# A change to a kernel

A Trainium2 kernel in raw Bass. Each change is traced through the code before it is run; then its result is given, and at the end why.

## The inputs

From the reference program:

~~~python
D_MODEL = 1024
BATCH = 1
SEQ = 256
DEPTH = 1
ATTN_HEADS = 8
HEAD_DIM = 64
ATTN_WIDTH = ATTN_HEADS * HEAD_DIM
Q_BLOCK = 128
POOL_WINDOWS = (2, 4, 8, 16)
POOL_GROUPS = len(POOL_WINDOWS)
POOL_WIDTH = D_MODEL - ATTN_WIDTH
POOL_GROUP_DIM = POOL_WIDTH // POOL_GROUPS
IN_WIDTH = 3 * ATTN_WIDTH + ATTN_HEADS + POOL_WIDTH
N_EXPERT_GROUPS = 4
EXPERTS_PER_GROUP = 8
TOP_K_EXPERT = 2
D_EXPERT = 256
N_MOD = 6
EPS = 1e-6
NEG_INF = -1e30
FGATE_BIAS_INIT = 3.0
CHUNK = 64
SB_HEADS = 8
SB_HEAD_DIM = 64
SB_WIDTH = SB_HEADS * SB_HEAD_DIM
HG_HEADS = 4
HG_HEAD_DIM = 128
HG_WIDTH = HG_HEADS * HG_HEAD_DIM
N_BRANCH = 2
D_FF = 4 * D_MODEL
IN_COLS = 3 * SB_WIDTH + 4 * HG_WIDTH + N_BRANCH * D_MODEL
_drawn_inputs = setup_inputs
def setup_inputs(seed=0):
    out = dict(first_inputs(seed))
    for name, value in second_inputs(seed + 1).items():
        if name != "x":
            out[name + "_2"] = value
    return out
def setup_inputs(seed=0):
    import zlib
    import numpy as np
    out = dict(_drawn_inputs(seed))
    spreads = {}
    factors = {'norm_mix_g': 6.121,
     'norm_ffn_g': 4.22,
     'b_fgate': 47.405,
     'b_router_group': 8.0,
     'b_router_expert': 8.0,
     'b_gate_2': 6.14,
     'lb_logits_2': 3.237,
     'hg_norm_g_2': 3.585}
    for name, (base, spread) in spreads.items():
        noise = np.random.default_rng([zlib.crc32(name.encode()), seed]).standard_normal(out[name].shape)
        drawn = base * np.exp(spread * noise) if base else spread * noise
        out[name] = __import__('jax').numpy.asarray(drawn.astype(out[name].dtype))
    for name, factor in factors.items():
        out[name] = (out[name] * factor).astype(out[name].dtype)
    return out
~~~

## The kernel

This version passes the check below. Parts that the changes do not touch are left out, as marked.

~~~python
import concourse.bass as bass
from concourse import mybir
from contextlib import ExitStack, contextmanager
# ... lines 4 to 16 stand in the diff
    p = np.arange(128)[:, None]
    f = np.arange(128)[None, :]
# ... lines 19 to 22 left out
    t["o32"] = np.full((128, 128), 1.0 / 32)
    t["ones"] = np.ones((128, 128))
# ... lines 25 to 33 stand in the diff
    for l in range(7):
        h = 1 << l
# ... lines 36 to 38 left out
    return np.ascontiguousarray(np.concatenate([np.asarray(t[n], np.float32) for n, _ in CONSTS], 1))
# ... lines 40 to 51 left out
        self.sem, self.n = sem, 0
# ... lines 53 to 57 left out
    def last(self):
        return self.sem, self.n
class Uncounted:
    def then_inc(self, sem, n):
        return self
# ... lines 63 to 76 left out
def flat(x):
    return x.rearrange("p a b -> p (a b)")
def build(nc, a, out):
    fp, fr, i32 = mybir.dt.float32, mybir.dt.float32r, mybir.dt.int32
    ACT, ALU, AX = mybir.ActivationFunctionType, mybir.AluOpType, mybir.AxisListType
    root = ExitStack()
    with root:
        def tensors(ctx):
            return lambda name, shape, dt=fp: ctx.enter_context(nc.sbuf_tensor(name, shape, dt))
# ... lines 86 to 93 stand in the diff
        wlo = [tensors(halves)(f"wlo{i}", [128, 2048], fr) for i in range(NS)]
        halves.close()
        raw += [sb(f"raw{NR + i}", [128, 2048]) for i in range(2 * NS)]
        cst = sb("cst", [128, NCONST])
        C, o_ = {}, 0
        for name, n in CONSTS:
            C[name] = cst[:, o_:o_ + n]
            o_ += n
# ... lines 102 to 109 stand in the diff
        cact = sb("cact", [128, 8])
        gcol = sb("gcol", [128, 4, 8])
# ... lines 112 to 114 left out
        ss = sb("ss", [128, 2])
        rs = sb("rs", [128, 2])
# ... lines 117 to 123 stand in the diff
        xn = t1("xn", [128, 2, 1024])
        bfg = t1("bfg", [128, 8])
# ... lines 126 to 144 left out
        acc = [t1(f"acc{i}", [128, 512]) for i in range(3)]
# ... lines 146 to 148 left out
        t2 = tensors(p2)
        big = t2("big", [128, 2, 32])
        OH = [t2(f"OH{i}", [128, 2, 32]) for i in range(2)]
        MK = t2("MK", [128, 2, 32])
        RK = t2("RK", [128, 2, 32])
        CN = t2("CN", [128, 32])
        r4 = [t2(f"r4{i}", [128, 2, 4]) for i in range(2)]
        r8 = [t2(f"r8{i}", [128, 2, 8]) for i in range(4)]
        r2 = [t2(f"r2{i}", [128, 2]) for i in range(6)]
        flagf = t2("flagf", [128, 1])
        RL = t2("RL", [128, 2, 36])
        ym = t2("ym", [128, 2, 1024])
# ... lines 161 to 163 left out
        t2a = tensors(p2a)
        WR = t2a("WR", [128, 8, 36])
        RB = t2a("RB", [128, 36])
        G = [t2a(f"G{i}", [128, 8, 256]) for i in range(2)]
        aT = [XT[:, i, :] for i in range(2)]
# ... lines 169 to 183 stand in the diff
        AT1 = XT[:, 0:2, 128:192]
        WT1 = ym[0:64, 1, 256:512]
# ... lines 186 to 190 left out
        Y = flat(gates[:, :, :]).rearrange("p (k t d) -> p k t d", k=2, t=2)
        xn2 = ta("xn2", [128, 2, 1024])
# ... lines 193 to 231 left out
        pieces = []
# ... lines 233 to 241 left out
        pieces += ada_block(4) + ada_block(5)
        pieces += [("w", w_out, b, k) for k in (1, 0) for b in range(2)]
# ... lines 244 to 254 stand in the diff
        for b in range(2):
            pieces += [("w", a["w_o_hg_2"], b, 0)]
# ... lines 257 to 266 left out
        split_no = {}
        for i in range(NP):
# ... lines 269 to 280 stand in the diff
            slot.append(k)
            in_slot[k] = i
        def low_on_pool(i):
            j = split_no[i]
# ... lines 285 to 297 stand in the diff
        steps = []
        def counter(name):
            steps.append(Steps(sem(name)))
# ... lines 301 to 305 left out
        moe_pe, moe_act, moe_dve = counter("moe_pe"), counter("moe_act"), counter("moe_dve")
        rt_dve = counter("rt_dve")
        x_pe, x_act, x_dve = counter("x_pe"), counter("x_act"), counter("x_dve")
        hyb_pe, hyb_act, hyb_dve, hyb_pool = counter("hyb_pe"), counter("hyb_act"), counter("hyb_dve"), counter("hyb_pool")
        ff_pe, ff_act, ff_dve = counter("ff_pe"), counter("ff_act"), counter("ff_dve")
        counting = [True]
        def at(name):
            if counting[0]:
                return Steps.count.get(name, (hi_made.sem, 1))
            return Steps.count[name]
        def landed(i):
# ... lines 317 to 324 stand in the diff
            def __init__(self, ids):
                self.ids, self.k = ids, 0
            def take(self, e, name):
                k = self.ids[self.k % len(self.ids)]
                self.k += 1
                if k in holder:
                    e.wait_ge(*at(("read", holder[k])))
                holder[k] = name
                bank_of[name] = k
                return ps[k]
        def bank(name):
            return ps[bank_of.get(name, 0)]
        def mm(e, o, l, r, start, stop):
            return e.matmul(o, l, r, start=start, stop=stop, skip_group_check=True)
# ... lines 339 to 342 left out
        def turn(e, o, x, p=128):
            return e.transpose(o, x, C["ident"][0:p, 0:p])
        def b3(x, n):
            return x.rearrange("p (a b) -> p a b", b=1).broadcast_to([128, x.shape[1], n])
        def row2(x):
            return x.rearrange("p (a b) -> p a b", a=1).broadcast_to([128, 2, x.shape[1]])
        def sp_load(e, upto):
            while cur["sp"] < min(upto, NP):
                i = cur["sp"]
                cur["sp"] += 1
                kind, w, b, k = pieces[i]
                r = ring[slot[i]]
                if earlier[i] is not None:
# ... lines 356 to 362 stand in the diff
        def sp_small(e, name, dst, src):
            e.dma_start(dst, src).then_inc(small[name], 16)
        def act_pieces(e, upto):
            while cur["act"] < upto:
                i = cur["act"]
                cur["act"] += 1
                kind, w, b, k = pieces[i]
# ... lines 370 to 400 left out
        def dve_pieces(e, upto):
            while cur["dve"] < upto:
                i = cur["dve"]
                cur["dve"] += 1
                kind, w, b, k = pieces[i]
                r = ring[slot[i]]
                if kind == "w" and not low_on_pool(i):
                    low_part(e, i, lo_dve)
                if kind == "ada" and k == 1 and b not in (0, 4):
                    dve_ada(e, b - 1)
# ... lines 411 to 416 left out
                e.tensor_tensor(d, d, p[:, :], ALU.add).then_inc(*mix_dve(("read", ("ada", b)), ("mod", b)))
# ... lines 418 to 438 left out
        def pe_ada(e, banks, b):
# ... lines 440 to 443 left out
            if b in (4, 5, 10, 11):
                mm(e, p[:, :], C["o32"], s[:, :], True, True).then_inc(*mix_pe(("ada_sum", b), ("accread", b)))
            else:
                for q in range(3):
                    mm(e, p[:, q:q + 1], s[:, 128 * q:128 * q + 128], C["o32"][:, 0:1], q == 0, False)
                mm(e, p[:, 3:4], s[:, 384:512], C["o32"][:, 0:1], False, True).then_inc(
                    *mix_pe(("ada_sum", b), ("accread", b)))
        def act_stat(e, t, ready, steps_, name):
            e.wait_ge(*ready)
            e.activation(flat(XT[:, 4 * t:4 * t + 4, :]), X[:, t, :], ACT.Square, accum_out=ss[:, t:t + 1]).then_inc(*steps_())
            e.wait_ge(*steps_.last())
            e.activation(rs[:, t:t + 1], ss[:, t:t + 1], ACT.Ln, bias=C["eps"], scale=1.0 / D).then_inc(*steps_())
            e.wait_ge(*steps_.last())
            e.activation(rs[:, t:t + 1], rs[:, t:t + 1], ACT.Exp, scale=-0.5).then_inc(*steps_((name, "rs", t)))
        def dve_scale(e, t, dst, steps_, name):
            e.wait_ge(*at((name, "rs", t)))
            e.tensor_scalar(dst[:, t, :], X[:, t, :], rs[:, t:t + 1], None, ALU.mult).then_inc(*steps_((name, "xn", t)))
# ... lines 461 to 468 left out
        def dve_columns(e, acols, bcols, steps_, name, parts=True):
# ... lines 470 to 486 left out
            e.tensor_tensor(XL[:, sl, :], XT[:, sl, :], XH[:, sl, :], ALU.subtract).then_inc(*steps_((name, "ready", q)))
# ... lines 488 to 492 left out
        def feature_major(e, banks, j, xname, steps_, name, between=None):
# ... lines 494 to 508 left out
        def token_major(e, banks, j, xname, steps_, name, between=None):
# ... lines 510 to 643 left out
            e.tensor_scalar(FF[:, :, 24:32], pf, -1.0, None, ALU.mult).then_inc(*mix_dve(("read", "cum"), "FF"))
# ... lines 645 to 685 left out
                    e.tensor_tensor(d, p[:, :], GTM[:, cs], ALU.mult).then_inc(*mix_dve(("read", ("mixed_out", t, b))))
# ... lines 687 to 707 left out
            e.tensor_copy(pT[b][:, :], p[:, 0:384]).then_inc(*mix_dve(("read", ("pt", h)), ("pT", h)))
# ... lines 709 to 827 left out
        def pe_mix_part(e, b, t, kb, j, first):
# ... lines 829 to 831 left out
            for c in range(4):
                e.wait_ge(*at(("cat", 4 * kb + c)))
                w = slice(512 * c, 512 * c + 512)
                i = mm3(e, ps[4 + 2 * b + t][:, :], (XH[:, 4 * kb + c, x], XL[:, 4 * kb + c, x]), (h[:, w], l[:, w]),
# ... lines 836 to 857 stand in the diff
                act_stat(e, t, at(("x1", t, 1)), moe_act, "n2")
# ... lines 859 to 864 left out
            e.activation(r4[1][:, :, :], r4[1][:, :, :], ACT.Exp).then_inc(*moe_act("lg_exp"))
            e.wait_ge(*at("ev_diff"))
            e.activation(r2[4][:, :], r2[4][:, :], ACT.Exp).then_inc(*moe_act("ev_exp"))
# ... lines 868 to 891 stand in the diff
            if g >= 2:
                e.wait_ge(*at(("gu", 2 * (g - 2) + 1)))
            for c in (2 * q, 2 * q + 1):
                e.activation(G[g % 2][:, c, :], p[:, 256 * (c % 2):256 * (c % 2) + 256], ACT.Identity, bias=BF[:, c:c + 1],
                             scale=AF[:, c:c + 1]).then_inc(*moe_act(*[("read", ("g", g, q)), ("G", g, q)] if c % 2 else []))
# ... lines 897 to 900 left out
        def dve_moe(e):
# ... lines 902 to 913 left out
            e.tensor_tensor(XNL[:, :, :], ym[:, :, :], XNH[:, :, :], ALU.subtract).then_inc(*rt_dve("xnl"))
# ... lines 915 to 922 stand in the diff
                    e.wait_ge(*at(("act_turned", y - 1)))
# ... lines 924 to 934 stand in the diff
                        e.wait_ge(*at(("act_turned", y - 2)))
# ... lines 936 to 943 stand in the diff
                e.wait_ge(*step.last())
                e.tensor_reduce(mx_[:, :], src, AX.X, ALU.max).then_inc(*step())
                e.wait_ge(*step.last())
                e.tensor_tensor(hot[:, :, :], src, b3(mx_[:, :], n), ALU.is_equal).then_inc(*step())
                e.wait_ge(*step.last())
                e.tensor_tensor(hot[:, :, :], hot[:, :, :], row2(C["desc"][:, 8 - n:8]), ALU.mult).then_inc(*step())
# ... lines 950 to 983 left out
            e.tensor_copy(CN[:, :], p[:, 64:96]).then_inc(*step(("read", "rank")))
# ... lines 985 to 990 left out
            e.tensor_tensor(r2[4][:, :], r2[2][:, :], r2[1][:, :], ALU.subtract).then_inc(*step("ev_diff"))
        def dve_pick(e, g):
            if g >= 2:
# ... lines 994 to 1017 stand in the diff
            e.tensor_reduce(r2[3][:, :], r4[1][:, :, :], AX.X, ALU.add).then_inc(*step())
            e.wait_ge(*step.last())
            e.reciprocal(r2[3][:, :], r2[3][:, :]).then_inc(*step())
            e.wait_ge(*at("ev_exp"))
            e.tensor_scalar(r2[0][:, :], r2[4][:, :], 1.0, None, ALU.add).then_inc(*step())
            e.wait_ge(*step.last())
            e.reciprocal(r2[0][:, :], r2[0][:, :]).then_inc(*step())
            e.wait_ge(*step.last())
            e.tensor_tensor(wgt[:, 0, :], r2[0][:, :], r2[3][:, :], ALU.mult).then_inc(*step())
            e.wait_ge(*step.last())
            e.tensor_tensor(wgt[:, 1, :], wgt[:, 0, :], r2[4][:, :], ALU.mult).then_inc(*step())
            e.wait_ge(*step.last())
# ... lines 1030 to 1038 stand in the diff
            pe_ada(e, banks, 11)
            p = banks.take(e, "route")
            e.wait_ge(*loaded("wr"))
            for c in range(8):
                e.wait_ge(*at(("n2", "T", c // 2)))
# ... lines 1044 to 1050 stand in the diff
            mm(e, p[:, 32:64], C["su"], MK[:, 1, :], False, True)
# ... lines 1052 to 1086 stand in the diff
            e.wait_ge(*at("xnh"))
            e.wait_ge(*at("xnl"))
            for c in (2 * q, 2 * q + 1):
                o = p[:, 256 * (c % 2):256 * (c % 2) + 256]
                cs = slice(128 * c, 128 * c + 128)
                mm(e, o, XNH[:, 0, cs], SS[g % 2][:, 0, :], True, False)
                mm(e, o, XNH[:, 1, cs], SS[g % 2][:, 1, :], False, False)
                mm(e, o, XNL[:, 0, cs], SS[g % 2][:, 0, :], False, False)
# ... lines 1095 to 1119 stand in the diff
            e.sem_clear(x_go[name])
        def overflow(e, name, body, steps_):
# ... lines 1122 to 1134 left out
        def sp_overflow(e):
            e.wait_ge(*at("flag"))
            f = e.value_load(flag[0:1, 0:1], min_val=0, max_val=1)
            with e.If(f > 0):
                for r_ in range(NE + 1):
                    e.wait_ge(x_met, len(x_go))
                    e.sem_clear(x_met)
                    for s_ in (x_pe.sem, x_act.sem, x_dve.sem, x_landed):
                        e.sem_clear(s_)
# ... lines 1144 to 1157 stand in the diff
                    e.tensor_scalar(W1[:, t, :], C["iota1"], M1[:, t, 0:1], OH[0][:, t, 0:1], ALU.is_equal, ALU.mult).then_inc(
                        *x_dve(("x", "picked", r)))
                e.wait_ge(*at(("x", "gathered", r)))
# ... lines 1161 to 1163 left out
                e.wait_ge(*at(("x", "silu", r)))
                e.tensor_tensor(A1, S1, ps[1][0:64, 256:512].rearrange("p (a b) -> p a b", a=4), ALU.mult).then_inc(
                    *x_dve(("x", "act", r)))
# ... lines 1167 to 1185 stand in the diff
                e.tensor_copy(x_[:, :, 0:31], RK[:, :, 0:31]).then_inc(*x_dve())
                e.wait_ge(*x_dve.last())
# ... lines 1188 to 1191 left out
        def pe_extra(e):
            for r in ROUNDS:
                e.wait_ge(*at(("x", "picked", r)))
                for c in range(8):
                    o, cs = ps[0][:, 64 * c:64 * c + 64], slice(128 * c, 128 * c + 128)
                    mm(e, o, XNH[:, 0, cs], XS[:, 0, :], True, False)
                    mm(e, o, XNH[:, 1, cs], XS[:, 1, :], False, False)
                    mm(e, o, XNL[:, 0, cs], XS[:, 0, :], False, False)
# ... lines 1200 to 1248 stand in the diff
            pool_pieces(e, 148)
            pool_decays(e, 2)
# ... lines 1251 to 1253 left out
        def pool_decays(e, hd):
# ... lines 1255 to 1277 left out
            e.tensor_scalar(e7[:, 1, :], bc[:, 1, :], -1.0, T[1], ALU.mult, ALU.add).then_inc(*hyb_pool())
            e.wait_ge(*hyb_pool.last())
            e.tensor_scalar(e7[:, 0, :], e6[:, 0, :], T[1], None, ALU.add).then_inc(*hyb_pool(("decays", hd)))
# ... lines 1281 to 1299 stand in the diff
            act_pieces(e, 136)
# ... lines 1301 to 1406 left out
        def act_gate(e, base, q):
# ... lines 1408 to 1413 left out
            for n in (2 * q, 2 * q + 1):
                o = 256 * (n % 2)
                e.activation(gates[:, base + n, :], bank(("gate", base, q))[:, o:o + 256], ACT.Identity,
                             bias=nbg[:, base + n:base + n + 1]).then_inc(
                    *hyb_act(*[("read", ("gate", base, q))] if n % 2 else []))
        def act_sigmoids(e, o):
# ... lines 1420 to 1422 left out
            e.activation(g, g, ACT.Sigmoid).then_inc(*hyb_act(("sig", o)))
            e.preload_act_table_set("natural_log_exp_and_others")
# ... lines 1425 to 1453 stand in the diff
            e.wait_ge(*loaded("lb"))
# ... lines 1455 to 1488 left out
                e.tensor_tensor_scan(tmpA[:, 256 * h:256 * h + 256], C["reset"], hgb[:, h, :], 0.0, ALU.mult, ALU.add).then_inc(
                    *hyb_dve("b"))
# ... lines 1491 to 1535 left out
                    e.tensor_tensor(d, d, row2(C["st01"]), ALU.mult).then_inc(*hyb_dve(("z_soft", i)))
# ... lines 1537 to 1836 left out
        for engine in (tensor_engine, scalar_engine, vector_engine, pool_engine, sync_engine):
# ... lines 1838 to 1859 left out
    gu = _np.concatenate([x["w_expert_gate"][0], x["w_expert_up"][0]], -1).reshape(32, 8, 128, 512)
    dn = x["w_expert_down"][0].reshape(32, 2, 128, 1024)
    w_exp = _np.concatenate([gu.transpose(0, 2, 1, 3).reshape(32, 128, 4096),
                             dn.transpose(0, 2, 1, 3).reshape(32, 128, 2048)], -1)
# ... lines 1864 to 1905 left out
~~~

## The check

Each version is built for the chip and then run in the instruction-level simulator with its race detector on. The run must end, and the outputs must be finite and agree with the reference within bounds. A version can fail by a data race, a semaphore race, a deadlock, NaN or inf, wrong values, a read of memory that it has not written, or a refusal by the build. The simulator fills memory that was never written with NaN and refuses most reads of bytes that still belong to an earlier tile. The race detector takes semaphore waits and drains, with what follows from them, as order. Queue order serves between TensorE's matmuls and transposes, except in the row-tile case below; on another engine it does not order a compute instruction's write after an earlier compute instruction's read, whatever the distance. It also counts as data races, when nothing orders them, two engines on one PSUM bank and 32-partition quadrant, reads included; two matmuls from different row tiles of one tiling mode into one bank and quadrant; and two Pool instructions in which different Q7 cores both read or both write the same 16 partitions, the cores being counted from each operand's start partition. A wait on an engine's compute instruction covers its earlier compute instructions. Most reads of SBUF or PSUM bytes last written under another tensor's name are refused, padding included.

## Change 1, to the kernel above

~~~diff
--- before.py
+++ after.py
@@ -4,13 +4,12 @@
 import numpy as np
 D = 1024
 NE = 32
-CAP = 64
-LIM = 64
-PASSES = 256 // LIM
+LIM = 32
+MORE = 64
 NR = 5
 NS = 4
 CONSTS = [("ident", 128), ("o32", 128), ("eps", 1), ("su", 128), ("ui", 128), ("ones", 128), ("neg", 256), ("negst", 128),
-          ("iota1", 64), ("desc", 8), ("eid", 32), ("maskA", 8), ("hgm", 1024), ("reset", 256), ("st01", 128)]
+          ("iota1", 64), ("desc", 8), ("maskA", 8), ("hgm", 1024), ("reset", 256), ("st01", 128)]
 NCONST = sum(n for _, n in CONSTS)
 NFIRST = 257
 def const_table():
@@ -25,9 +24,8 @@
     t["neg"] = np.concatenate([np.zeros((128, 128)), np.where(f <= p, 0.0, -1e30)], 1)
     t["negst"] = np.where(p < f, 0.0, -1e30)
     t["st01"] = (p < f)
-    t["iota1"] = np.broadcast_to(np.where(np.arange(64) < LIM, np.arange(1, 65), -1000), (128, 64))
+    t["iota1"] = np.broadcast_to(np.arange(1, 65), (128, 64))
     t["desc"] = np.broadcast_to(np.arange(8, 0, -1), (128, 8))
-    t["eid"] = np.broadcast_to(np.arange(32) * CAP, (128, 32))
     t["maskA"] = (p % 8 == np.arange(8)[None, :]) & (p < 16)
     t["eps"] = np.full((128, 1), 1e-6)
     m = [p == f]
@@ -86,8 +84,8 @@
         def sem(name):
             return root.enter_context(nc.semaphore(name))
         sb = tensors(root)
-        ps = [root.enter_context(nc.psum_tensor(f"ps{i}", [128, 512], fp)) for i in range(8)]
-        ydram = nc.dram_tensor("y_scratch", [NE * CAP, D], fp, kind="Internal").ap()
+        psum = root.enter_context(nc.psum_tensor("psum", [128, 4096], fp))
+        ps = [psum[:, 512 * i:512 * i + 512] for i in range(8)]
         raw = [sb(f"raw{i}", [128, 2048]) for i in range(NR)]
         halves = ExitStack()
         whi = [tensors(halves)(f"whi{i}", [128, 2048], fr) for i in range(NS)]
@@ -102,8 +100,14 @@
         X = sb("X", [128, 2, 1024])
         GT = sb("GT", [128, 2048])
         GTM, GTF = GT[:, 0:1024], GT[:, 1024:2048]
-        XH = sb("XH", [128, 8, 256], fr)
-        XL = sb("XL", [128, 8, 256], fr)
+        both = ExitStack()
+        XH = tensors(both)("XH", [128, 8, 256], fr)
+        XL = tensors(both)("XL", [128, 8, 256], fr)
+        both.close()
+        overlay = ExitStack()
+        XWG = tensors(overlay)("XWG", [128, 4096])
+        overlay.close()
+        raw += [sb(f"raw{NR + 2 * NS + i}", [128, 2048]) for i in range(2)]
         XT = sb("XT", [128, 8, 256])
         cc = sb("cc", [128, 8])
         ce = sb("ce", [128, 8])
@@ -117,7 +121,6 @@
         rq = sb("rq", [128, 2])
         sq2 = sb("sq2", [128, 2])
         flag = sb("flag", [1, 1], i32)
-        idx = sb("idx", [128, 2, 2], i32)
         wgt = sb("wgt", [128, 2, 2])
         p1 = ExitStack()
         t1 = tensors(p1)
@@ -169,15 +172,15 @@
         sa = [XT[:, 4 + i, :] for i in range(2)]
         ac = [XT[:, 6 + i, :] for i in range(2)]
         SS = [t2a(f"SS{i}", [128, 2, 256], fr) for i in range(2)]
+        SW = t2a("SW", [128, 2, 256])
+        WT = [t2a(f"WT{i}", [128, 256]) for i in range(2)]
         AF, BF = acol[:, 1, :], mcol[:, 2, :]
         lg, le = RL[:, :, 0:4], RL[:, :, 4:36]
-        inside = [r8[0][:, :, 0], r8[0][:, :, 1]]
         p2a.close()
-        XW = t2("XW", [128, 6144])
+        XWD = raw[NR + 2 * NS - 1]
         XS = t2("XS", [128, 2, 64], fr)
         W1 = ym[:, 1, 0:128].rearrange("p (a b) -> p a b", a=2)
         M1 = ym[:, 1, 128:192].rearrange("p (a b) -> p a b", a=2)
-        T1 = ym[:, 1, 512:1024]
         Y1 = ym[0:64, 0, :]
         S1 = XT[0:64, 0:4, 64:128]
         A1 = XT[0:64, 4:8, 64:128]
@@ -244,11 +247,11 @@
         for b in range(6, 12):
             pieces += ada_block(b)
         E0 = len(pieces)
-        for y in range(NE // 2 + 1):
-            if y < NE // 2:
-                pieces += [("exp", a["w_exp"], 2 * y + s, k) for k in range(2) for s in range(2)]
+        for y in range(NE // 4 + 1):
+            if y < NE // 4:
+                pieces += [("exp", a["w_exp"], 4 * y + s, k) for k in range(2) for s in range(4)]
             if y:
-                pieces += [("exp", a["w_exp"], 2 * y - 2 + s, 2) for s in range(2)]
+                pieces += [("exp", a["w_exp"], 4 * y - 4 + s, 2) for s in range(4)]
         E1 = len(pieces)
         for b in [3, 5, 6, 4, 0, 1, 2, 7, 8, 9, 10]:
             pieces += [("w", a["w_in_2"], b, k) for k in range(2)]
@@ -269,12 +272,12 @@
             if pieces[i][0] == "w":
                 split_no[i] = len(split_no)
         ring = [r[:, :] for r in raw]
+        turns = [(E0 + k) % NR for k in range(NR)] + [NR + k + NS * h for k in range(NS) for h in range(2)] + [13, 14]
         slot, use, earlier, in_slot, last_exp = [], [], [], {}, {}
         for i in range(NP):
             k = i % NR
             if pieces[i][0] == "exp":
-                k = (i - E0) % len(ring)
-                k = (E0 + k) % NR if k < NR else k
+                k = turns[(i - E0) % 15 if i < E1 - 6 else i - E1 + 13]
                 last_exp[k] = i
             earlier.append(in_slot.get(k))
             use.append(1 + slot.count(k))
@@ -285,13 +288,11 @@
             if i < E0:
                 return j in (3, 5) or j >= 7
             if i < E1 + 20:
-                return i == E1 + 4
+                return i in (E1, E1 + 1, E1 + 4)
             return j % 3 == 0
         raw_landed = [sem(f"raw_landed{i}") for i in range(len(ring))]
         small = {n: sem(f"ld_{n}") for n in ("c", "first", "cst", "badc", "g", "x", "wf", "bfg", "bands", "pw", "psc", "gtm", "gtf",
                                              "fin", "wr", "rb", "lb", "bg", "hng", "fg")}
-        y_stored = [sem(f"y_stored{i}") for i in range(2)]
-        y_gathered = [sem(f"y_gathered{i}") for i in range(4)]
         out_stored = [sem(f"out_stored{i}") for i in range(2)]
         x_landed, x_met = sem("x_landed"), sem("x_met")
         x_go = {n: sem(f"x_go_{n}") for n in ("pe", "act", "dve", "pool")}
@@ -317,8 +318,6 @@
             return raw_landed[slot[i]], 16 * use[i]
         def loaded(name):
             return small[name], 16
-        def gathered(t, i):
-            return y_gathered[2 * t + i], 16
         cur = {}
         bank_of, holder = {}, {}
         class Banks:
@@ -356,7 +355,7 @@
                     e.wait_ge(*at(("freed", earlier[i])))
                 if kind == "exp":
                     if slot[i] >= NR:
-                        e.wait_ge(*at(("wread", 8 + (slot[i] - NR) % NS)))
+                        e.wait_ge(*at(("wread", 8 + (slot[i] - NR) % NS if slot[i] < NR + 2 * NS else 11)))
                     e.dma_start(r, w[b, :, 2048 * k:2048 * k + 2048]).then_inc(raw_landed[slot[i]], 16)
                 else:
                     e.dma_start(r, w[b, k, :, :]).then_inc(raw_landed[slot[i]], 16)
@@ -836,22 +835,15 @@
                         first and c == 0, not first and c == 3)
             return i
         X1 = [("x1", t, b) for t in range(2) for b in range(2)] + [("wread", 11)]
-        NY = NE // 2
+        NQ = NE // 4
         xi = {(pieces[i][2], pieces[i][3]): i for i in range(E0, E1)}
-        def y_kept(y):
-            return y_stored[y % 2], 16 * (y // 2 + 1)
         def sp_moe(e):
             for n in X1:
                 e.wait_ge(*at(n))
-            sp_small(e, "fin", GTM, a["norm_final_g"].rearrange("(a n) -> a n", a=1).broadcast_to([128, 1024]))
             sp_small(e, "wr", WR[:, :, :], a["w_router"])
             sp_small(e, "rb", RB[:, :], a["b_router"][0:1, :].broadcast_to([128, 36]))
-            for y in range(NY + 1):
-                sp_load(e, E1 + 2 if y == NY else min(E0 + 4 + 6 * (y + 2), E1))
-                if y:
-                    e.wait_ge(*at(("y", y - 1, 0)))
-                    e.wait_ge(*at(("y", y - 1, 1)))
-                    e.dma_start(ydram[128 * (y - 1):128 * y, :], ym[:, (y - 1) % 2, :]).then_inc(y_stored[(y - 1) % 2], 16)
+            sp_small(e, "fin", GTM, a["norm_final_g"].rearrange("(a n) -> a n", a=1).broadcast_to([128, 1024]))
+            sp_load(e, E1 + NR)
         def act_moe(e):
             for t in range(2):
                 e.wait_ge(*at(("p_turned", 7)))
@@ -868,24 +860,20 @@
             e.preload_act_table(ACT.Silu)
             for q in range(4):
                 act_gather(e, 0, q)
-            for y in range(NY + 1):
-                if y < NY:
-                    b, p = y % 2, bank(("gu", y))
-                    e.wait_ge(*at(("gu", y)))
-                    if y >= 2:
-                        e.wait_ge(*at(("act", y - 2)))
-                    e.activation(sa[b], p[:, 0:256], ACT.Silu).then_inc(*moe_act(("silu", y)))
-                    if y // 2 + 1 < NE // 4:
-                        for q in range(2):
-                            act_gather(e, y // 2 + 1, 2 * (y % 2) + q)
-                if y:
-                    y_out(e, e.activation, y - 1, 0, moe_act, ACT.Copy)
+            for y in range(NQ):
+                e.wait_ge(*at(("w_turned", y)))
+                if y >= 2:
+                    e.wait_ge(*at(("combined", y - 2)))
+                e.activation(WT[y % 2][:, :], bank(("w", y))[:, 0:256], ACT.Copy).then_inc(*moe_act(("read", ("w", y)), ("WT", y)))
+                b, p = y % 2, bank(("gu", y))
+                e.wait_ge(*at(("gu", y)))
+                if y >= 2:
+                    e.wait_ge(*at(("act", y - 2)))
+                e.activation(sa[b], p[:, 0:256], ACT.Silu).then_inc(*moe_act(("silu", y)))
+                if y // 2 + 1 < NE // 8:
+                    for q in range(2):
+                        act_gather(e, y // 2 + 1, 2 * (y % 2) + q)
             act_pieces(e, E1 + 2)
-        def y_out(e, op, y, n, steps_, *how):
-            d = ym[:, y % 2, 512 * n:512 * n + 512]
-            e.wait_ge(*at(("down", y, n)))
-            e.wait_ge(*(y_kept(y - 2) if y >= 2 else at("xnl")))
-            op(d, bank(("d", y, n))[:, :], *how).then_inc(*steps_(("read", ("d", y, n)), ("y", y, n)))
         def act_gather(e, g, q):
             p = bank(("g", g, q))
             e.wait_ge(*at(("gathered", g, q)))
@@ -915,8 +903,10 @@
             dve_route(e)
             dve_pick(e, 0)
             dve_pick(e, 1)
-            for y in range(NY + 1):
-                if y and y % 2 == 0 and y // 2 + 1 < NE // 4:
+            dve_weights(e)
+            dve_spread(e, 0)
+            for y in range(NQ + 1):
+                if y and y % 2 == 0 and y // 2 + 1 < NE // 8:
                     dve_pick(e, y // 2 + 1)
                 if y:
                     b = (y - 1) % 2
@@ -924,11 +914,9 @@
                     if y >= 3:
                         e.wait_ge(*at(("down", y - 3, 1)))
                     e.tensor_copy(aT[b], bank(("t", y - 1))[:, 0:256]).then_inc(*moe_dve(("read", ("t", y - 1)), ("a", y - 1)))
-                if y in (3, 4):
-                    dve_slots(e, y - 3)
-                if y == 5:
-                    dve_weights(e)
-                if y < NY:
+                if y % 2 and y // 2 + 1 < NE // 8:
+                    dve_spread(e, y // 2 + 1)
+                if y < NQ:
                     b = y % 2
                     e.wait_ge(*at(("silu", y)))
                     if y >= 2:
@@ -936,8 +924,12 @@
                     e.tensor_tensor(ac[b], sa[b], bank(("gu", y))[:, 256:512], ALU.mult).then_inc(
                         *moe_dve(("read", ("gu", y)), ("act", y)))
                 if y:
-                    y_out(e, e.tensor_copy, y - 1, 1, moe_dve)
-            dve_pieces(e, E1 + 2)
+                    for n in range(2):
+                        cs = slice(512 * n, 512 * n + 512)
+                        e.wait_ge(*at(("down", y - 1, n)))
+                        e.wait_ge(*at(("combined", y - 3) if y >= 3 else "xnl"))
+                        e.tensor_tensor(ym[:, (y - 1) % 2, cs], bank(("d", y - 1, n))[:, :], GTF[:, cs], ALU.mult).then_inc(
+                            *moe_dve(("read", ("d", y - 1, n)), ("y", y - 1, n)))
         def dve_route(e):
             step = rt_dve
             def first_max(src, n, mx_, hot):
@@ -994,24 +986,19 @@
                 e.wait_ge(*at(("gathered", g - 2, 3)))
             e.wait_ge(*at("places"))
             for t in range(2):
-                e.tensor_tensor(SS[g % 2][:, t, :].rearrange("p (a b) -> p a b", a=4),
-                                C["iota1"].rearrange("p (a b) -> p a b", a=1).broadcast_to([128, 4, 64]),
-                                b3(MK[:, t, 4 * g:4 * g + 4], 64), ALU.is_equal).then_inc(
+                e.tensor_tensor(SS[g % 2][:, t, :].rearrange("p (a b) -> p a b", a=8),
+                                C["iota1"][:, 0:LIM].rearrange("p (a b) -> p a b", a=1).broadcast_to([128, 8, LIM]),
+                                b3(MK[:, t, 8 * g:8 * g + 8], LIM), ALU.is_equal).then_inc(
                     *moe_dve(*[("picked", g)] if t else []))
-        def dve_slots(e, i):
-            step = rt_dve
-            e.tensor_tensor(big[:, :, :], RK[:, :, :], OH[i][:, :, :], ALU.mult).then_inc(*step())
-            e.wait_ge(*step.last())
-            e.tensor_reduce(r2[3][:, :], big[:, :, :], AX.X, ALU.add).then_inc(*step())
-            e.wait_ge(*step.last())
-            e.tensor_scalar(inside[i], r2[3][:, :], float(LIM), None, ALU.is_lt).then_inc(*step())
-            e.wait_ge(*step.last())
-            e.tensor_scalar(r2[3][:, :], r2[3][:, :], LIM - 1.0, None, ALU.min).then_inc(*step())
-            e.tensor_tensor(big[:, :, :], OH[i][:, :, :], row2(C["eid"]), ALU.mult).then_inc(*step())
-            e.wait_ge(*step.last())
-            e.tensor_reduce(r2[5][:, :], big[:, :, :], AX.X, ALU.add).then_inc(*step())
-            e.wait_ge(*step.last())
-            e.tensor_tensor(idx[:, i, :], r2[3][:, :], r2[5][:, :], ALU.add).then_inc(*step(("idx", i)))
+        def dve_spread(e, g):
+            e.wait_ge(*at(("picked", g)))
+            e.wait_ge(*at("weights"))
+            if g:
+                e.wait_ge(*at(("w_turned", 2 * g - 1)))
+            for t in range(2):
+                e.tensor_tensor(SW[:, t, :].rearrange("p (a b) -> p a b", a=8),
+                                SS[g % 2][:, t, :].rearrange("p (a b) -> p a b", a=8),
+                                b3(OH[0][:, t, 8 * g:8 * g + 8], LIM), ALU.mult).then_inc(*moe_dve(*[("spread", g)] if t else []))
         def dve_weights(e):
             step = rt_dve
             e.wait_ge(*at("lg_exp"))
@@ -1030,9 +1017,7 @@
             for i in range(2):
                 e.tensor_tensor(OH[i][:, :, :], OH[i][:, :, :], b3(wgt[:, i, :], 32), ALU.mult).then_inc(*step())
             e.wait_ge(*step.last())
-            e.tensor_tensor(OH[0][:, :, :], OH[0][:, :, :], OH[1][:, :, :], ALU.add).then_inc(*step())
-            for i in range(2):
-                e.tensor_tensor(wgt[:, i, :], wgt[:, i, :], inside[i], ALU.mult).then_inc(*step("weights"))
+            e.tensor_tensor(OH[0][:, :, :], OH[0][:, :, :], OH[1][:, :, :], ALU.add).then_inc(*step("weights"))
         def pe_moe(e, banks):
             for q in range(4):
                 pe_turn(e, banks, ym, q, moe_pe, "n2")
@@ -1044,7 +1029,14 @@
                 for t in range(2):
                     i = mm(e, p[:, 36 * t:36 * t + 36], XT[:, c, 128 * t:128 * t + 128], WR[:, c, :], c + t == 0, c == 7)
             i.then_inc(*moe_pe("routed"))
-            p = banks.take(e, "rank")
+            for k in range(4, 8):
+                if k in holder:
+                    e.wait_ge(*at(("read", holder[k])))
+            for t in range(2):
+                for n in range(2):
+                    mm(e, ps[4 + 2 * t + n], C["ident"], X[:, t, 512 * n:512 * n + 512], True, False)
+                    holder[4 + 2 * t + n] = ("acc", t)
+            p = Banks([0]).take(e, "rank")
             e.wait_ge(*at("mask"))
             mm(e, p[:, 0:32], C["su"], MK[:, 0, :], True, True)
             mm(e, p[:, 32:64], C["ones"], MK[:, 0, :], True, False)
@@ -1052,35 +1044,53 @@
             mm(e, p[:, 64:96], C["ones"], MK[:, 0, :], True, False)
             mm(e, p[:, 64:96], C["ones"], MK[:, 1, :], False, True).then_inc(*moe_pe("ranked"))
             e.wait_ge(*at("ev_diff"))
-            gb, ub, tb, db = Banks([0, 1]), Banks([2, 3]), Banks([4]), Banks([5, 6, 7])
+            gb, ub, db, tb = Banks([0, 2]), Banks([1]), Banks([2, 0]), Banks([3])
             for q in range(4):
                 pe_gather(e, gb, 0, q)
-            for y in range(NY + 1):
-                if y < NY:
+            gb = db
+            for y in range(NQ + 1):
+                if y < NQ:
                     p = pe_gate_up(e, ub.take(e, ("gu", y)), y, 0)
                 if y:
                     b, p_ = (y - 1) % 2, tb.take(e, ("t", y - 1))
                     e.wait_ge(*at(("act", y - 1)))
                     turn(e, p_[:, 0:128], ac[b][:, 0:128])
                     turn(e, p_[:, 128:256], ac[b][:, 128:256]).then_inc(*moe_pe(("act_turned", y - 1)))
-                if y < NY:
+                if y < NQ:
+                    p_ = tb.take(e, ("w", y))
+                    e.wait_ge(*at(("spread", y // 2)))
+                    for t in range(2):
+                        i = turn(e, p_[:, 128 * t:128 * t + 128], SW[:, t, 128 * (y % 2):128 * (y % 2) + 128])
+                    i.then_inc(*moe_pe(("w_turned", y)))
+                if y >= 2:
+                    pe_combine(e, y - 2)
+                if y < NQ:
                     pe_gate_up(e, p, y, 1)
-                    if y // 2 + 1 < NE // 4:
+                    if y // 2 + 1 < NE // 8:
                         for q in range(2):
                             pe_gather(e, gb, y // 2 + 1, 2 * (y % 2) + q)
                 if y:
-                    b, i = (y - 1) % 2, [xi[(2 * y - 2 + s, 2)] for s in range(2)]
-                    e.wait_ge(*landed(i[0]))
-                    e.wait_ge(*landed(i[1]))
+                    b, i = (y - 1) % 2, [xi[(4 * y - 4 + s, 2)] for s in range(4)]
+                    for s in range(4):
+                        e.wait_ge(*landed(i[s]))
                     e.wait_ge(*at(("a", y - 1)))
                     for n in range(2):
                         p_ = db.take(e, ("d", y - 1, n))
                         for f in range(2):
-                            for s in range(2):
+                            for s in range(4):
                                 w = slice(1024 * f + 512 * n, 1024 * f + 512 * n + 512)
-                                x = mm(e, p_[64 * s:64 * s + 64, :], aT[b][:, 128 * f + 64 * s:128 * f + 64 * s + 64],
+                                x = mm(e, p_[32 * s:32 * s + 32, :], aT[b][:, 128 * f + 32 * s:128 * f + 32 * s + 32],
                                        ring[slot[i[s]]][:, w], f == 0, f == 1)
-                        x.then_inc(*moe_pe(("down", y - 1, n), *[("freed", i[0]), ("freed", i[1])] if n else []))
+                        x.then_inc(*moe_pe(("down", y - 1, n), *[("freed", i[s]) for s in range(4)] if n else []))
+            pe_combine(e, NQ - 1)
+        def pe_combine(e, y):
+            e.wait_ge(*at(("WT", y)))
+            for n in range(2):
+                e.wait_ge(*at(("y", y, n)))
+                for t in range(2):
+                    x = mm(e, ps[4 + 2 * t + n], WT[y % 2][:, 128 * t:128 * t + 128], ym[:, y % 2, 512 * n:512 * n + 512],
+                           False, y == NQ - 1)
+            x.then_inc(*moe_pe(("combined", y)))
         def pe_gather(e, gb, g, q):
             p = gb.take(e, ("g", g, q))
             e.wait_ge(*at(("picked", g)))
@@ -1095,25 +1105,23 @@
                 i = mm(e, o, XNL[:, 1, cs], SS[g % 2][:, 1, :], False, True)
             i.then_inc(*moe_pe(("gathered", g, q)))
         def pe_gate_up(e, p, y, half):
-            g, i = y // 2, [xi[(2 * y + s, half)] for s in range(2)]
-            e.wait_ge(*landed(i[0]))
-            e.wait_ge(*landed(i[1]))
+            g, i = y // 2, [xi[(4 * y + s, half)] for s in range(4)]
+            for s in range(4):
+                e.wait_ge(*landed(i[s]))
             for c in range(4 * half, 4 * half + 4):
                 if y % 2 == 0:
                     e.wait_ge(*at(("G", g, c // 2)))
-                for s in range(2):
-                    xs = slice(128 * (y % 2) + 64 * s, 128 * (y % 2) + 64 * s + 64)
-                    x = mm(e, p[64 * s:64 * s + 64, :], G[g % 2][:, c, xs], ring[slot[i[s]]][:, 512 * (c % 4):512 * (c % 4) + 512],
+                for s in range(4):
+                    xs = slice(128 * (y % 2) + 32 * s, 128 * (y % 2) + 32 * s + 32)
+                    x = mm(e, p[32 * s:32 * s + 32, :], G[g % 2][:, c, xs], ring[slot[i[s]]][:, 512 * (c % 4):512 * (c % 4) + 512],
                            c == 0, c == 7)
-            x.then_inc(*moe_pe(("freed", i[0]), ("freed", i[1]), *[("gu", y)] if half else []))
+            x.then_inc(*moe_pe(*[("freed", i[s]) for s in range(4)], *[("gu", y)] if half else []))
             return p
-        MOE_END = [("read", ("gu", NY - 1)), ("read", ("t", NY - 1)), ("read", ("g", NE // 4 - 1, 3)), ("down", NY - 1, 1),
-                   ("read", ("d", NY - 1, 0)), ("read", ("d", NY - 1, 1)), "weights"]
+        MOE_END = [("read", ("gu", NQ - 1)), ("read", ("t", NQ - 1)), ("read", ("w", NQ - 1)), ("read", ("g", NE // 8 - 1, 3)),
+                   ("combined", NQ - 1), ("read", ("d", NQ - 1, 0)), ("read", ("d", NQ - 1, 1)), "weights"]
         def moe_ended(e):
             for n in MOE_END:
                 e.wait_ge(*at(n))
-            for y in (NY - 2, NY - 1):
-                e.wait_ge(*y_kept(y))
         def meet(e, name):
             e.sem_inc(x_met, 1)
             e.wait_ge(x_go[name], 1)
@@ -1144,14 +1152,15 @@
                     for s_ in x_go.values():
                         e.sem_inc(s_, 1)
                     if r_ < NE:
-                        e.dma_start(XW[:, :], a["w_exp"][r_, :, :]).then_inc(x_landed, 16)
+                        e.dma_start(XWG[:, :], a["w_exp"][r_, :, 0:4096]).then_inc(x_landed, 16)
+                        e.dma_start(XWD[:, :], a["w_exp"][r_, :, 4096:6144]).then_inc(x_landed, 16)
             e.end_ifs()
-        ROUNDS = range(1, PASSES)
+        ROUNDS = range((256 - LIM + MORE - 1) // MORE)
         def dve_extra(e):
             for r in ROUNDS:
-                if r > 1:
+                if r:
                     e.wait_ge(*at(("x", "added", r - 1)))
-                e.tensor_scalar(M1[:, :, 0:1], MK[:, :, 0:1], -float(LIM * r), None, ALU.add).then_inc(*x_dve())
+                e.tensor_scalar(M1[:, :, 0:1], MK[:, :, 0:1], -float(LIM + MORE * r), None, ALU.add).then_inc(*x_dve())
                 e.wait_ge(*x_dve.last())
                 for t in range(2):
                     e.tensor_scalar(XS[:, t, :], C["iota1"], M1[:, t, 0:1], None, ALU.is_equal).then_inc(*x_dve())
@@ -1167,19 +1176,12 @@
                 e.wait_ge(*at(("x", "turned", r)))
                 for i in range(4):
                     e.tensor_copy(AT1[64 * (i % 2):64 * (i % 2) + 64, i // 2, :], ps[2][0:64, 64 * i:64 * i + 64]).then_inc(*x_dve())
-                e.tensor_copy(WT1, ps[3][0:64, 0:256]).then_inc(*x_dve(("x", "A", r)))
+                e.tensor_copy(WT1, ps[2][0:64, 256:512]).then_inc(*x_dve(("x", "A", r)))
                 for n in range(2):
                     e.wait_ge(*at(("x", "down", r, n)))
-                    e.tensor_copy(Y1[:, 512 * n:512 * n + 512], ps[4][0:64, :]).then_inc(*x_dve(("x", "y", r, n)))
-                for t in range(2):
-                    for n in range(2):
-                        cs = slice(512 * n, 512 * n + 512)
-                        e.wait_ge(*at(("x", "spread", r, t, n)))
-                        e.tensor_tensor(T1, ps[5][:, :], GTF[:, cs], ALU.mult).then_inc(*x_dve())
-                        e.wait_ge(*x_dve.last())
-                        e.tensor_tensor(X[:, t, cs], X[:, t, cs], T1, ALU.add).then_inc(
-                            *x_dve(("x", "added", r, t, n), *[("x", "added", r)] if t and n else []))
-            e.wait_ge(*x_dve.last())
+                    cs = slice(512 * n, 512 * n + 512)
+                    e.tensor_tensor(Y1[:, cs], ps[3][0:64, :], GTF[0:64, cs], ALU.mult).then_inc(*x_dve(("x", "y", r, n)))
+            e.wait_ge(*at(("x", "added", ROUNDS[-1])))
             for x_ in (MK, OH[0]):
                 e.tensor_copy(RK[:, :, 0:31], x_[:, :, 1:32]).then_inc(*x_dve())
                 e.wait_ge(*x_dve.last())
@@ -1200,49 +1202,38 @@
                     i = mm(e, o, XNL[:, 1, cs], XS[:, 1, :], False, True)
                 i.then_inc(*x_pe(("x", "gathered", r)))
                 e.wait_ge(*at(("x", "G", r)))
-                e.wait_ge(x_landed, 16)
+                e.wait_ge(x_landed, 32)
                 for c in range(8):
-                    i = mm(e, ps[1][0:64, :], XT[:, c, 0:64], XW[:, 512 * c:512 * c + 512], c == 0, c == 7)
+                    i = mm(e, ps[1][0:64, :], XT[:, c, 0:64], XWG[:, 512 * c:512 * c + 512], c == 0, c == 7)
                 i.then_inc(*x_pe(("x", "gu", r)))
                 e.wait_ge(*at(("x", "act", r)))
                 for i in range(4):
                     turn(e, ps[2][0:64, 64 * i:64 * i + 64], A1[:, i, :], 64)
-                turn(e, ps[3][0:64, 0:128], W1[:, 0, :])
-                turn(e, ps[3][0:64, 128:256], W1[:, 1, :]).then_inc(*x_pe(("x", "turned", r)))
+                turn(e, ps[2][0:64, 256:384], W1[:, 0, :])
+                turn(e, ps[2][0:64, 384:512], W1[:, 1, :]).then_inc(*x_pe(("x", "turned", r)))
                 e.wait_ge(*at(("x", "A", r)))
                 for n in range(2):
                     if n:
                         e.wait_ge(*at(("x", "y", r, 0)))
                     for f in range(2):
-                        i = mm(e, ps[4][0:64, :], AT1[:, f, :], XW[:, 4096 + 1024 * f + 512 * n:4096 + 1024 * f + 512 * n + 512],
+                        i = mm(e, ps[3][0:64, :], AT1[:, f, :], XWD[:, 1024 * f + 512 * n:1024 * f + 512 * n + 512],
                                f == 0, f == 1)
                     i.then_inc(*x_pe(("x", "down", r, n)))
                 e.wait_ge(*at(("x", "y", r, 1)))
                 for t in range(2):
                     for n in range(2):
-                        if t or n:
-                            e.wait_ge(*at(("x", "added", r, t - (1 - n), 1 - n) if not n else ("x", "added", r, t, 0)))
-                        mm(e, ps[5][:, :], WT1[:, 128 * t:128 * t + 128], Y1[:, 512 * n:512 * n + 512], True, True).then_inc(
-                            *x_pe(("x", "spread", r, t, n)))
+                        i = mm(e, ps[4 + 2 * t + n], WT1[:, 128 * t:128 * t + 128], Y1[:, 512 * n:512 * n + 512], False, True)
+                i.then_inc(*x_pe(("x", "added", r)))
         def w2(n):
             return split_no[E1] + n
         def sp_hybrid(e):
             moe_ended(e)
-            e.wait_ge(*gathered(1, 1))
-            sp_load(e, E1 + 2 + NR)
-            e.wait_ge(*at(("x_kept", 1)))
             sp_small(e, "lb", lbr[:, :, :], a["lb_cols"])
             sp_small(e, "bg", nbg[:, :], a["b_gate_cols"])
             sp_small(e, "hng", hng[:, :], a["hg_norm_cols"])
             sp_load(e, 164 + NR)
         def pool_hybrid(e):
             moe_ended(e)
-            e.wait_ge(*at(("idx", 0)))
-            e.wait_ge(*at(("idx", 1)))
-            for t in range(2):
-                for i in range(2):
-                    e.indirect_dma_start(Y[:, i, t, :], None, ydram[:, :],
-                                         bass.IndirectOffsetOnAxis(idx[:, i, t:t + 1], 0)).then_inc(y_gathered[2 * t + i], 16)
             pool_pieces(e, 142)
             pool_decays(e, 0)
             pool_decays(e, 1)
@@ -1281,19 +1272,21 @@
         def act_hybrid(e):
             moe_ended(e)
             e.preload_act_table_set("natural_log_exp_and_others")
-            e.wait_ge(*at("weights"))
-            for t in range(2):
-                e.wait_ge(*gathered(t, 0))
-                e.activation(Y[:, 0, t, :], Y[:, 0, t, :], ACT.Copy, scale=wgt[:, 0, t:t + 1]).then_inc(*hyb_act(("y0", t)))
-            for t in range(2):
-                act_stat(e, t, at(("x2", t)), hyb_act, "first")
+            for t in range(2):
+                e.wait_ge(*at(("combined", NQ - 1) if t == 0 else ("xg", 1)))
+                e.activation(flat(XT[:, 4 * t:4 * t + 4, :]), psum[:, 2048 + 1024 * t:3072 + 1024 * t], ACT.Square,
+                             accum_out=ss[:, t:t + 1]).then_inc(*hyb_act(("sq", t)))
+            e.wait_ge(*hyb_act.last())
+            e.activation(rs[:, :], ss[:, :], ACT.Ln, bias=C["eps"], scale=1.0 / D).then_inc(*hyb_act())
+            e.wait_ge(*hyb_act.last())
+            e.activation(rs[:, :], rs[:, :], ACT.Exp, scale=-0.5).then_inc(*hyb_act("rs"))
+            for t in (1, 0):
                 e.wait_ge(*at(("xg", t)))
                 e.activation(Y[:, 0, t, :], Y[:, 1, t, :], ACT.Square, accum_out=sq2[:, t:t + 1]).then_inc(*hyb_act(("sq2", t)))
-            for t in range(2):
-                e.wait_ge(*at(("s2", t)))
-                e.activation(rq[:, t:t + 1], sq2[:, t:t + 1], ACT.Ln, bias=C["eps"], scale=1.0 / D).then_inc(*hyb_act())
-                e.wait_ge(*hyb_act.last())
-                e.activation(rq[:, t:t + 1], rq[:, t:t + 1], ACT.Exp, scale=-0.5).then_inc(*hyb_act(("rq", t)))
+            e.wait_ge(*at("s2"))
+            e.activation(rq[:, :], sq2[:, :], ACT.Ln, bias=C["eps"], scale=1.0 / D).then_inc(*hyb_act())
+            e.wait_ge(*hyb_act.last())
+            e.activation(rq[:, :], rq[:, :], ACT.Exp, scale=-0.5).then_inc(*hyb_act("rq"))
             act_high(e, hyb_act, "n3")
             e.wait_ge(*at("lb_less"))
             e.activation(lb[:, :], lb[:, :], ACT.Exp).then_inc(*hyb_act("lb_exp"))
@@ -1425,29 +1418,22 @@
         SB_PIECES = [154, 154, 154, 156, 156, 158, 158, 159, 159, 160, 160]
         def dve_hybrid(e):
             moe_ended(e)
-            for t in range(2):
-                y0, y1, x_ = Y[:, 0, t, :], Y[:, 1, t, :], X[:, t, :]
-                e.wait_ge(*at(("y0", t)))
-                e.wait_ge(*gathered(t, 1))
-                e.scalar_tensor_tensor(out=y0, in0=y1, scalar=wgt[:, 1, t:t + 1], in1=y0, op0=ALU.mult, op1=ALU.add).then_inc(
-                    *hyb_dve())
+            for t in (1, 0):
+                e.wait_ge(*loaded("fin"))
+                if t == 0:
+                    e.wait_ge(*at(("sq", 0)))
+                e.tensor_tensor(Y[:, 1, t, :], psum[:, 2048 + 1024 * t:3072 + 1024 * t], GTM, ALU.mult).then_inc(
+                    *hyb_dve(("xg", t), ("read", ("acc", t))))
+            e.wait_ge(*at("rs"))
+            e.wait_ge(*at(("sq2", 0)))
+            e.tensor_tensor(sq2[:, :], sq2[:, :], rs[:, :], ALU.mult).then_inc(*hyb_dve())
+            e.wait_ge(*hyb_dve.last())
+            e.tensor_tensor(sq2[:, :], sq2[:, :], rs[:, :], ALU.mult).then_inc(*hyb_dve("s2"))
+            e.wait_ge(*at("rq"))
+            e.tensor_tensor(rq[:, :], rq[:, :], rs[:, :], ALU.mult).then_inc(*hyb_dve())
+            for t in range(2):
                 e.wait_ge(*hyb_dve.last())
-                e.wait_ge(*at(("mod", 10)))
-                e.wait_ge(*at(("mod", 11)))
-                e.tensor_tensor(y0, y0, GTF[:, :], ALU.mult).then_inc(*hyb_dve())
-                e.wait_ge(*hyb_dve.last())
-                e.tensor_tensor(x_, x_, y0, ALU.add).then_inc(*hyb_dve(("x2", t)))
-                e.wait_ge(*hyb_dve.last())
-                e.wait_ge(*loaded("fin"))
-                e.tensor_tensor(y1, x_, GTM, ALU.mult).then_inc(*hyb_dve(("xg", t)))
-            for t in range(2):
-                r_, q_, s2 = rs[:, t:t + 1], rq[:, t:t + 1], sq2[:, t:t + 1]
-                e.wait_ge(*at(("sq2", t)))
-                e.scalar_tensor_tensor(out=s2, in0=s2, scalar=r_, in1=r_, op0=ALU.mult, op1=ALU.mult).then_inc(*hyb_dve(("s2", t)))
-                e.wait_ge(*at(("rq", t)))
-                e.tensor_tensor(q_, q_, r_, ALU.mult).then_inc(*hyb_dve())
-                e.wait_ge(*hyb_dve.last())
-                e.tensor_scalar(xn2[:, t, :], Y[:, 1, t, :], q_, None, ALU.mult).then_inc(*hyb_dve(("n3", "xn", t)))
+                e.tensor_scalar(xn2[:, t, :], Y[:, 1, t, :], rq[:, t:t + 1], None, ALU.mult).then_inc(*hyb_dve(("n3", "xn", t)))
             dve_columns(e, gcol[:, 2, :], None, hyb_dve, "n3")
             for t in range(2):
                 e.tensor_scalar(X[:, t, :], Y[:, 1, t, :], rs[:, t:t + 1], None, ALU.mult).then_inc(*hyb_dve(("x_kept", t)))
~~~

### Trace

1. The hunks, in order.
- Constants: `LIM = 32`, `MORE = 64`; `CAP`, `PASSES` and `eid` go; `iota1` becomes a plain 1..64.
- PSUM: one `psum` [128, 4096], with `ps[i]` as 512-column views; `ydram` goes.
- SBUF: XH/XL are closed, then overlaid by `XWG` and by raw13/raw14; `idx` and `XW` go; `SW` and `WT` come; `XWD` is raw12.
- Ring: four experts per step, a `turns` table of 15 slots, `low_on_pool` widened, `y_stored` and `y_gathered` removed.
- MoE: combine by matmul in banks 4 to 7; `GTF` applied inside the MoE; banks 0 to 3 reassigned.
- Overflow: four rounds, banks 0 to 3, accumulating into banks 4 to 7.
- Hybrid: x2 is read from PSUM, statistics are reordered, and SP's `x_kept` wait goes.

2. Overlay bytes. XH and XL are 8*256*4 = 8192 B each. XWG is 16384 B and raw13, raw14 are 8192 B each, so the same 16384 B are reused. Who still reads XH/XL when slots 13 and 14 are filled? `sp_moe` first waits on X1, which holds ("wread", 11), and `sp_load` waits on it again for those slots. That is PE's last w_out read and covers its earlier ones. The n2 path uses XNH/XNL. The hybrid's XH writes come after `moe_ended`, which waits on ("combined", 7). Closed.

3. Space. p2a is now 1152+144+16384+4096+2048+2048 = 25872 B; the old later part of t2 was XW 24576 plus XS 512 = 25088 B. Growth is 784 B there, less 128 B of `eid` and 16 B of `idx`. The full total stands in left-out lines.

4. Ring. There are 96 expert pieces. Indices 5..14 of `turns` give slots 5, 9, 6, 10, 7, 11, 8, 12, 13, 14. Pieces 0..89 make six turns; the last six take indices 7..12, slots 6, 10, 7, 11, 8, 12. Could a load wait on a piece used later? Piece 90 (a down piece of y=6) waits on 82 (gate/up of y=7, half 0), and 92..95 wait on 84..87 (half 1). PE at y=7 does half 0, half 1, then down 6, the same order as the loads. Pieces E1..E1+4 reuse slots 0..4, holding 75..79. No cycle.

5. `act_pieces(e, E1 + 2)` writes whi0 and whi1, raw5 and raw6. Raw5 ends early and raw6 with piece 90, freed at down 6. The wait through `last_exp` is in left-out lines. Low parts of E1 and E1+1 go to Pool, so the removed `dve_pieces(e, E1 + 2)` would find none of its own.

6. Did that removed call perform ada 11? The printed `dve_ada(e, b - 1)` leaves block 11 to a separate call, which is left out. The old loop took all eight banks and waited on every holder's read, so that read had to precede the old loop's progress. GTF is now read by DVE without waits on ("mod", 10) or ("mod", 11). `e.wait_ge(*at(("down", y - 1, n)))` comes from PE after ("a", y-1), a DVE instruction that covers earlier DVE writes. Closed for an ada call before the loop.

7. Acc banks. PE waits on the holders of 4..7, then `mm(e, ps[4 + 2 * t + n], C["ident"], X..., True, False)`. These start matmuls clear and set the bits over four quadrants; later combines add with start False. Each output is one 2 KiB bank. X is complete, since the n2 turns depend on ("x1", t, 1). After these start matmuls nothing else starts a group in 4..7 during the MoE or overflow: rank uses 0, gathers use 0 and 2, gate/up 1, transposes 3, down 2 and 0.

8. Four experts write partitions 32s..32s+31 from K=128 operands. These are column tiles at 0, 32, 64, 96, positions the Trainium skill's tensor engine page allows. Zero regions are per quadrant, so each s keeps its own group between half 0 and half 1.

9. First trips. y=0: PE does half 0, takes bank 3 for ("w", 0), waits on spread 0, turns SW, then half 1 and gathers (1,0), (1,1). DVE did pick 0, pick 1, weights and spread 0 before its loop, needing only ACT's `lg_exp` and `ev_exp`, which precede ACT's gathers. ACT writes WT0, then silu 0. y=1: PE takes ("t", 0) after ACT's read of ("w", 0), then ("w", 1) after DVE's a(0). DVE does a(0), then spread 1 waits on w_turned 1, which PE reaches with a(0) done. Then act 1, then y(0) after down 0. No cycle.

10. Middle, y=2: pick 2 waits on gathered (0,3). Could it overwrite SS[0] under spread 0's read? DVE has passed w_turned 1, and PE waited on spread 0 before it. PE's combine 0 waits on WT0 and on y(0), written in DVE's trip 1. ACT's trip 2 waits on combined 0, before PE's half 1. Gather (2,0) takes bank 2 after DVE's read of d(0,0), in trip 1. Last, y=8: t 7 waits on ACT's read of w 7, then combine 6, down 7, combine 7. It ends.

11. Reuse: ym's buffer waits on combined y-3, WT on combined y-2, SW on w_turned 2g-1. Empty slots give finite rows, since G is zero times AF plus BF, and WT is zero there. In bank 1 DVE's `act` waits on ACT's `silu`, so the two never meet in it.

12. Overflow. 287//64 = 4 rounds cover places from 33 upward. `wait_ge(x_landed, 32)` needs both DMAs in full. Ps[2] holds the A turns (K=64) and the W1 turns (K=128): different tiling modes, disjoint columns, nothing accumulating. Ps[3]'s second half waits on ("x","y",r,0). WT1 and Y1 reads are covered by later PE increments before rewriting. The final `added` wait replaces the old closing wait on `x_dve.last()`. The spread adds on set bits.

13. Hybrid. DVE reads banks 6-7 (t=1) while ACT reads 4-5 (t=0); ACT's t=1 waits on ("xg", 1) and DVE's t=0 on ("sq", 0), so they swap safely. Multi-bank reads are allowed by the advanced details page of the Trainium skill.

14. ("read", ("acc", 1)) fires before ACT's Square of t=1. Could PE enter bank 6 or 7 then? A turn of xn2 needs rq, hence `rs`, hence both squares. PE's hybrid opening is left out; only work independent of n3 would expose this.

15. SP no longer waits on x_kept before loading lbr, nbg and hng. `moe_ended` and the overflow meeting cover the MoE's buffers; an alias with Y or xn2 would matter, but the placements are left out. In DVE, `sq2` waits on rs and on ("sq2", 0), the later of ACT's pair, and `rq` waits on ACT's `rq`. Closed.

16. Forecast: no certain fault follows from the printed lines. The riskiest new access is ACT's read of banks 6-7 after the release at `xg`; PE's next data need `rs`, and `e.wait_ge(*hyb_act.last())` after both squares closes that. The removed x_kept wait is the other residue. A pass is the likelier result.

Verdict before the run: it passes the check (chance of passing: 72 in 100).

### Result

The version passed the check.

## Why change 1 passed

A near version failed with a data race:

~~~text
PsumBankConflict: PSUM bank conflict (core 0): Activation READ(psum) and the earlier DVE READ(psum) both use PSUM bank 4, partitions 0-31, and nothing orders them: the earlier instruction is DVE instruction #240 and engine Activation is only synchronized with DVE instructions through #239.
Prior Instruction I-8035 : DVE TensorTensor wait:S[ld_fin]>=16 out=[dt.float32@gates_set+2048:[[4096, 128], [1, 1024]]] in=[dt.float32@psum_set+2048:[[4096, 128], [1, 1024]], dt.float32@GT_set:[[2048, 128], [1, 1024]]] op=AluOpType.mult  update:S[hyb_dve]++1
[cut]
~~~

From that version to this one (the hunks that bear on the fault; one other is left out):

~~~diff
--- before.py
+++ after.py
@@ -1274,12 +1274,18 @@
             e.preload_act_table_set("natural_log_exp_and_others")
             for t in range(2):
-                act_stat(e, t, at(("combined", NQ - 1)), hyb_act, "first", psum[:, 2048 + 1024 * t:3072 + 1024 * t])
+                e.wait_ge(*at(("combined", NQ - 1) if t == 0 else ("xg", 1)))
+                e.activation(flat(XT[:, 4 * t:4 * t + 4, :]), psum[:, 2048 + 1024 * t:3072 + 1024 * t], ACT.Square,
+                             accum_out=ss[:, t:t + 1]).then_inc(*hyb_act(("sq", t)))
+            e.wait_ge(*hyb_act.last())
+            e.activation(rs[:, :], ss[:, :], ACT.Ln, bias=C["eps"], scale=1.0 / D).then_inc(*hyb_act())
+            e.wait_ge(*hyb_act.last())
+            e.activation(rs[:, :], rs[:, :], ACT.Exp, scale=-0.5).then_inc(*hyb_act("rs"))
+            for t in (1, 0):
                 e.wait_ge(*at(("xg", t)))
                 e.activation(Y[:, 0, t, :], Y[:, 1, t, :], ACT.Square, accum_out=sq2[:, t:t + 1]).then_inc(*hyb_act(("sq2", t)))
-            for t in range(2):
-                e.wait_ge(*at(("s2", t)))
-                e.activation(rq[:, t:t + 1], sq2[:, t:t + 1], ACT.Ln, bias=C["eps"], scale=1.0 / D).then_inc(*hyb_act())
-                e.wait_ge(*hyb_act.last())
-                e.activation(rq[:, t:t + 1], rq[:, t:t + 1], ACT.Exp, scale=-0.5).then_inc(*hyb_act(("rq", t)))
+            e.wait_ge(*at("s2"))
+            e.activation(rq[:, :], sq2[:, :], ACT.Ln, bias=C["eps"], scale=1.0 / D).then_inc(*hyb_act())
+            e.wait_ge(*hyb_act.last())
+            e.activation(rq[:, :], rq[:, :], ACT.Exp, scale=-0.5).then_inc(*hyb_act("rq"))
             act_high(e, hyb_act, "n3")
             e.wait_ge(*at("lb_less"))
@@ -1413,16 +1419,20 @@
         def dve_hybrid(e):
             moe_ended(e)
-            for t in range(2):
+            for t in (1, 0):
                 e.wait_ge(*loaded("fin"))
-                e.tensor_tensor(Y[:, 1, t, :], psum[:, 2048 + 1024 * t:3072 + 1024 * t], GTM, ALU.mult).then_inc(*hyb_dve(("xg", t)))
-            for t in range(2):
-                r_, q_, s2 = rs[:, t:t + 1], rq[:, t:t + 1], sq2[:, t:t + 1]
-                e.wait_ge(*at(("sq2", t)))
-                e.scalar_tensor_tensor(out=s2, in0=s2, scalar=r_, in1=r_, op0=ALU.mult, op1=ALU.mult).then_inc(
-                    *hyb_dve(("s2", t), ("read", ("acc", t))))
-                e.wait_ge(*at(("rq", t)))
-                e.tensor_tensor(q_, q_, r_, ALU.mult).then_inc(*hyb_dve())
+                if t == 0:
+                    e.wait_ge(*at(("sq", 0)))
+                e.tensor_tensor(Y[:, 1, t, :], psum[:, 2048 + 1024 * t:3072 + 1024 * t], GTM, ALU.mult).then_inc(
+                    *hyb_dve(("xg", t), ("read", ("acc", t))))
+            e.wait_ge(*at("rs"))
+            e.wait_ge(*at(("sq2", 0)))
+            e.tensor_tensor(sq2[:, :], sq2[:, :], rs[:, :], ALU.mult).then_inc(*hyb_dve())
+            e.wait_ge(*hyb_dve.last())
+            e.tensor_tensor(sq2[:, :], sq2[:, :], rs[:, :], ALU.mult).then_inc(*hyb_dve("s2"))
+            e.wait_ge(*at("rq"))
+            e.tensor_tensor(rq[:, :], rq[:, :], rs[:, :], ALU.mult).then_inc(*hyb_dve())
+            for t in range(2):
                 e.wait_ge(*hyb_dve.last())
-                e.tensor_scalar(xn2[:, t, :], Y[:, 1, t, :], q_, None, ALU.mult).then_inc(*hyb_dve(("n3", "xn", t)))
+                e.tensor_scalar(xn2[:, t, :], Y[:, 1, t, :], rq[:, t:t + 1], None, ALU.mult).then_inc(*hyb_dve(("n3", "xn", t)))
             dve_columns(e, gcol[:, 2, :], None, hyb_dve, "n3")
             for t in range(2):
~~~

The easiest place to break is the hybrid's opening, where ACT and DVE both read the accumulators in banks 4 to 7. The PSUM skill page counts two engines on one bank and 32-partition quadrant as a collision, reads included, and the message applies that rule.

In the near version both engines start at t=0. ACT's `act_stat` reads `psum[:, 2048 + 1024 * t:3072 + 1024 * t]` while DVE's `tensor_tensor`, printed at `psum_set+2048` with only `wait:S[ld_fin]>=16`, reads the same banks 4 and 5. ACT is synchronized with DVE only through #239 and the DVE read is #240, so nothing orders the pair.

Here DVE runs `for t in (1, 0)`, so it begins in banks 6 and 7 while ACT begins in 4 and 5. ACT's t=1 read waits on `("xg", 1)`, DVE's own read of 6 and 7. DVE's t=0 read waits on `("sq", 0)`, ACT's read of 4 and 5. The two swap halves without meeting, and neither wait closes a cycle, since each names the other engine's first read of the accumulators.

The accumulation holds too: `True, False` opens one group in each of banks 4 to 7, and the later takes in the MoE use banks 0 to 3.

On a chip. No chip run of this version is shown, and a pass in the simulator leaves that open.

The trace in hindsight. The forecast was right. Step 13 decided it: it names the `("xg", 1)` and `("sq", 0)` waits that the near version lacked before its PSUM reads (its `xg` wait stood only after `act_stat`). 

The recounts of the 96 pieces, slots 6, 10, 7, 11, 8, 12, the four overflow rounds and 25872 against 25088 bytes agree with the code. Steps 3, 5, 6, 14 and 15 rest partly on left-out lines: the space total, the `last_exp` wait, ada block 11, PE's hybrid opening and the placement of `lbr`, `nbg` and `hng`. Step 16 relies on step 14 for its early release. The pass settles these for the simulator's check.

To carry over. When a PSUM result is moved from SBUF tiles to direct reads by two engines, check that every bank both read has a wait between the two reads, since reads alone collide per bank and quadrant.
